# A change to a kernel

A Trainium2 kernel in Tile for eight cores. Each change is traced through the code before it is run; then its result is given, and at the end why.

## The reference

~~~python
import jax, jax.numpy as jnp
from jax import lax
import numpy as np
D_MODEL = 1024
BATCH = 1
SEQ = 1024
DEPTH = 1
CHUNK = 64
N_MEM = 256
HGRN_HEADS = 4
HGRN_DK = 128
HGRN_DV = 128
HGRN_QK = HGRN_HEADS * HGRN_DK
HGRN_WIDTH = HGRN_HEADS * HGRN_DV
SB_HEADS = 8
SB_HEAD_DIM = 64
SB_WIDTH = SB_HEADS * SB_HEAD_DIM
SB_BLOCK = 128
XATTN_HEADS = 4
XATTN_HEAD_DIM = D_MODEL // XATTN_HEADS
D_FF = ((8 * D_MODEL // 3 + 255) // 256) * 256
EPS = 1e-6
IN_SIZES = (HGRN_QK, HGRN_QK, HGRN_WIDTH, HGRN_WIDTH, SB_WIDTH, SB_WIDTH, SB_WIDTH)
IN_OFFSETS = tuple(int(v) for v in np.cumsum(IN_SIZES)[:-1])
D_IN = int(sum(IN_SIZES))
kernel_name = 'hybrid_hgrn2_stickbreaking_xattn_block'
def rms_norm(x, gain):
    xf = x.astype(jnp.float32)
    y = xf * lax.rsqrt(jnp.mean(xf * xf, axis=-1, keepdims=True) + EPS)
    return (y * gain.astype(jnp.float32)).astype(x.dtype)
def hgrn2_mixer(q, f_pre, i, g, lb, norm_gain):
    B, T, _ = q.shape
    nc = T // CHUNK
    f32 = jnp.float32
    lbf = lb.astype(f32)
    q = jax.nn.silu(q.astype(f32))
    f = lbf + (1.0 - lbf) * jax.nn.sigmoid(f_pre.astype(f32))
    k = 1.0 - f
    log_f = jnp.log(f)
    def to_chunks(t, d):
        return t.reshape(B, nc, CHUNK, HGRN_HEADS, d).transpose(1, 0, 3, 2, 4)
    qc = to_chunks(q, HGRN_DK)
    kc = to_chunks(k, HGRN_DK)
    lfc = to_chunks(log_f, HGRN_DK)
    vc = to_chunks(i.astype(f32), HGRN_DV)
    tri = jnp.tril(jnp.ones((CHUNK, CHUNK), dtype=bool))[:, :, None]
    def step(S, xs):
        q_c, k_c, lf_c, v_c = xs
        b = jnp.cumsum(lf_c, axis=-2)
        diff = b[:, :, :, None, :] - b[:, :, None, :, :]
        decay = jnp.where(tri, jnp.exp(jnp.where(tri, diff, 0.0)), 0.0)
        scores = jnp.einsum('bhtd,bhsd,bhtsd->bhts', q_c, k_c, decay)
        o = (jnp.einsum('bhts,bhsv->bhtv', scores, v_c)
             + jnp.einsum('bhtd,bhdv->bhtv', q_c * jnp.exp(b), S))
        b_last = b[:, :, -1:, :]
        S = (jnp.exp(b_last[:, :, 0, :])[..., None] * S
             + jnp.einsum('bhsd,bhsv->bhdv', k_c * jnp.exp(b_last - b), v_c))
        return S, o
    S0 = jnp.zeros((B, HGRN_HEADS, HGRN_DK, HGRN_DV), f32)
    _, o = lax.scan(step, S0, (qc, kc, lfc, vc))
    o = o.transpose(1, 0, 3, 2, 4).reshape(B, T, HGRN_HEADS, HGRN_DV)
    o = rms_norm(o, norm_gain.reshape(HGRN_HEADS, HGRN_DV)).reshape(B, T, HGRN_WIDTH)
    return (o * jax.nn.silu(g.astype(f32))).astype(g.dtype)
def stick_breaking_mixer(q, k, v):
    B, T, _ = q.shape
    f32 = jnp.float32
    nq = T // SB_BLOCK
    scale = SB_HEAD_DIM ** -0.5
    qh = q.astype(f32).reshape(B, T, SB_HEADS, SB_HEAD_DIM).transpose(0, 2, 1, 3)
    kh = k.astype(f32).reshape(B, T, SB_HEADS, SB_HEAD_DIM).transpose(0, 2, 1, 3)
    vh = v.astype(f32).reshape(B, T, SB_HEADS, SB_HEAD_DIM).transpose(0, 2, 1, 3)
    qb = qh.reshape(B, SB_HEADS, nq, SB_BLOCK, SB_HEAD_DIM).transpose(2, 0, 1, 3, 4)
    key_pos = jnp.arange(T)
    def block(args):
        q_blk, blk = args
        z = jnp.einsum('bhqd,bhkd->bhqk', q_blk, kh) * scale
        q_pos = blk * SB_BLOCK + jnp.arange(SB_BLOCK)
        causal = key_pos[None, :] < q_pos[:, None]
        log_rest = jnp.where(causal, jax.nn.log_sigmoid(-z), 0.0)
        between = lax.cumsum(log_rest, axis=3, reverse=True) - log_rest
        log_a = jax.nn.log_sigmoid(z) + between
        a = jnp.where(causal, jnp.exp(log_a), 0.0)
        return jnp.einsum('bhqk,bhkd->bhqd', a, vh)
    o = lax.map(block, (qb, jnp.arange(nq)))
    o = o.transpose(1, 0, 3, 2, 4).reshape(B, T, SB_WIDTH)
    return o.astype(q.dtype)
def cross_attention(h, m, w_q, w_kv, w_o):
    B, T, _ = h.shape
    f32 = jnp.float32
    q = (h @ w_q).reshape(B, T, XATTN_HEADS, XATTN_HEAD_DIM)
    k, v = jnp.split(m @ w_kv, 2, axis=-1)
    k = k.reshape(B, N_MEM, XATTN_HEADS, XATTN_HEAD_DIM)
    v = v.reshape(B, N_MEM, XATTN_HEADS, XATTN_HEAD_DIM)
    s = jnp.einsum('bthd,bnhd->bhtn', q.astype(f32), k.astype(f32)) * (XATTN_HEAD_DIM ** -0.5)
    p = jax.nn.softmax(s, axis=-1)
    o = jnp.einsum('bhtn,bnhd->bthd', p, v.astype(f32)).reshape(B, T, D_MODEL)
    return o.astype(h.dtype) @ w_o
def swiglu(h, w_in, w_out):
    gate, up = jnp.split(h @ w_in, 2, axis=-1)
    return (jax.nn.silu(gate) * up) @ w_out
def setup_float32(seed: int = 0) -> dict:
    key = jax.random.key(0)
    ks = jax.random.split(key, 20)
    def w(k, shape, fan_in):
        return jax.random.normal(k, shape, jnp.float32) * fan_in ** -0.5
    def gain(k, shape):
        return 1.0 + 0.02 * jax.random.normal(k, shape, jnp.float32)
    return dict(
        x=jax.random.normal(ks[0], (BATCH, SEQ, D_MODEL), jnp.float32),
        mem=jax.random.normal(ks[1], (BATCH, N_MEM, D_MODEL), jnp.float32),
        g_mix=gain(ks[2], (DEPTH, D_MODEL)),
        w_in=w(ks[3], (DEPTH, D_MODEL, D_IN), D_MODEL),
        lb_table=0.5 * jax.random.normal(ks[4], (DEPTH + 1, HGRN_QK), jnp.float32),
        g_hgrn=gain(ks[5], (DEPTH, HGRN_WIDTH)),
        w_gate=w(ks[6], (DEPTH, D_MODEL, 2 * D_MODEL), D_MODEL),
        w_proj_a=w(ks[7], (DEPTH, HGRN_WIDTH, D_MODEL), HGRN_WIDTH),
        w_proj_b=w(ks[8], (DEPTH, SB_WIDTH, D_MODEL), SB_WIDTH),
        w_out=w(ks[9], (DEPTH, D_MODEL, D_MODEL), D_MODEL),
        g_xattn=gain(ks[10], (DEPTH, D_MODEL)),
        g_mem=gain(ks[11], (DEPTH, D_MODEL)),
        w_xq=w(ks[12], (DEPTH, D_MODEL, D_MODEL), D_MODEL),
        w_xkv=w(ks[13], (DEPTH, D_MODEL, 2 * D_MODEL), D_MODEL),
        w_xo=w(ks[14], (DEPTH, D_MODEL, D_MODEL), D_MODEL),
        g_ffn=gain(ks[15], (DEPTH, D_MODEL)),
        w_ffn_in=w(ks[16], (DEPTH, D_MODEL, 2 * D_FF), D_MODEL),
        w_ffn_out=w(ks[17], (DEPTH, D_FF, D_MODEL), D_FF),
        g_final=gain(ks[18], (D_MODEL,)),
    )
def reference_float32(x, mem, g_mix, w_in, lb_table, g_hgrn, w_gate, w_proj_a, w_proj_b, w_out,
              g_xattn, g_mem, w_xq, w_xkv, w_xo, g_ffn, w_ffn_in, w_ffn_out, g_final):
    lb_all = jnp.cumsum(jax.nn.softmax(lb_table.astype(jnp.float32), axis=0), axis=0)
    for l in range(DEPTH):
        h = rms_norm(x, g_mix[l])
        q_a, f_a, i_a, o_a, q_b, k_b, v_b = jnp.split(h @ w_in[l], IN_OFFSETS, axis=-1)
        y_a = hgrn2_mixer(q_a, f_a, i_a, o_a, lb_all[l], g_hgrn[l])
        y_b = stick_breaking_mixer(q_b, k_b, v_b)
        gate_a, gate_b = jnp.split(jax.nn.sigmoid(h @ w_gate[l]), 2, axis=-1)
        merged = gate_a * (y_a @ w_proj_a[l]) + gate_b * (y_b @ w_proj_b[l])
        x = x + merged @ w_out[l]
        x = x + cross_attention(rms_norm(x, g_xattn[l]), rms_norm(mem, g_mem[l]),
                                w_xq[l], w_xkv[l], w_xo[l])
        x = x + swiglu(rms_norm(x, g_ffn[l]), w_ffn_in[l], w_ffn_out[l])
    return rms_norm(x, g_final)
_drawn_inputs = setup_float32
def setup_float32(seed=0):
    import zlib
    import numpy as np
    out = dict(_drawn_inputs(seed))
    spreads = {}
    factors = {'g_mix': 4.231,
     'lb_table': 2.915,
     'g_hgrn': 8.0,
     'g_xattn': 8.0,
     'g_mem': 8.0,
     'g_ffn': 14.431,
     'g_final': 8.453}
    for name, (base, spread) in spreads.items():
        noise = np.random.default_rng([zlib.crc32(name.encode()), seed]).standard_normal(out[name].shape)
        drawn = base * np.exp(spread * noise) if base else spread * noise
        out[name] = __import__('jax').numpy.asarray(drawn.astype(out[name].dtype))
    for name, factor in factors.items():
        out[name] = (out[name] * factor).astype(out[name].dtype)
    return out
def setup_inputs():
    return {k: jnp.asarray(v).astype(jnp.bfloat16) for k, v in setup_float32(0).items()}
def reference(**inputs):
    out = reference_float32(**{k: v.astype(jnp.float32) for k, v in inputs.items()})
    return jax.tree.map(lambda v: v.astype(jnp.bfloat16), out)
~~~

## The kernel

This version passes the check below. Parts that the changes do not touch are left out, as marked.

~~~python
import numpy as np
from concourse import mybir
import concourse.bass as bass
from concourse.libnrt import PhysicalAddress, get_dma_mask_from_physical, logical_to_physical_core_id
BF = mybir.dt.bfloat16
HF = mybir.dt.float16
F32 = mybir.dt.float32
U16 = mybir.dt.uint16
AF = mybir.ActivationFunctionType
ALU = mybir.AluOpType
AX = mybir.AxisListType
RG = [list(range(8))]
EPS = 1e-6
CORES = ("core_a", "core_b", "hbm")
def input_shard_spec():
    return {"w_gate": (None, None, CORES)}
def _consts():
    i = np.arange(128)
    eye = (i[:, None] == i[None, :]).astype(np.float32)
    later = -(i[:, None] >= i[None, :]).astype(np.float32)
    neg = -np.ones((128, 128), np.float32)
    pos = np.ones((128, 128), np.float32)
# ... lines 23 to 32 left out
def kernel(tc, ins, outs):
# ... lines 34 to 36 left out
    V, S, G, T = nc.vector, nc.scalar, nc.gpsimd, nc.tensor
# ... lines 38 to 41 left out
    def load(out, in_, eng=None, depth=4):
        d = (eng or nc.sync).dma_start(out=out, in_=in_)
        if len(window) >= depth:
            tc.add_manual_dep(d.ins, window[-depth].ins.name, sync_dep, reason="prefetch window")
        window.append(d)
        return d
    def after(a, b):
        tc.add_manual_dep(a.ins, b.ins.name, order_dep, reason="order")
        return a
# ... lines 51 to 55 left out
    ):
        rot = tc.sbuf_pool(name="rot", bufs=2)
        rp = rot.__enter__()
        def bank():
            return pp.tile([128, 512], F32, name="bank", tag="bank")
        def zbank():
            return pq.tile([128, 512], F32, name="zbank", tag="z")
        tables = []
        def table(*prev):
            t = S.preload_act_table_set("natural_log_exp_and_others")
            for p in prev:
                after(t, p)
            tables.append(t)
        def after_table(a):
            return after(a, tables[-1])
        table()
        def at(name, shape, dt, off):
            return wp.tile(shape, dt, name=name, offset=off)
        def c4(ap):
            return ap.rearrange("p (c t) -> p c t", t=128)
        x_sb = []
        xin = ins["x"][0]
        wi = ins["w_in"][0].rearrange("(k p) n -> p k n", p=128)
        def load_x(j):
            t = at("x%d" % j, [128, 1024], BF, 2048 * j)
            x_sb.append(t)
            return load(t[:], xin[j * 128:(j + 1) * 128, :], depth=8)
        def load_rows(w, nm, step):
            v = ins[nm][0].rearrange("(k p) n -> p k n", p=128)
            for k in range(0, v.shape[1], step):
                load(w[:, k:k + step, :], v[:, k:k + step, :])
        cb = kp.tile([128, 768], HF, name="cb")
        ident, later, neg, _, strict, fill = (cb[:, i * 128:(i + 1) * 128] for i in range(6))
        idb = kp.tile([128, 128], BF, name="idb")
        gr = kp.tile([32, 128], BF, name="gr")
        lr = kp.tile([2, 128], BF, name="lr")
        oneb = kp.tile([128, 128], BF, name="oneb")
# ... lines 93 to 97 left out
        def load_gain(i):
            nm = ("g_mix", "g_xattn", "g_mem", "g_ffn")[i]
            nc.sync.dma_start(out=gr[8 * i:8 * i + 8, :], in_=ins[nm][0].rearrange("(k p) -> k p", p=128))
        pid = nc.partition_id()
# ... lines 102 to 121 left out
        ghb = kp.tile([128, 128], BF, name="ghb")
        load(ghb[:], ins["g_hgrn"][0:1, bass.ds(head * 128, 128)].to_broadcast([128, 128]))
        cm = kp.tile([128, 1024], U16, name="cm")
        load(cm[:], cm_d[:])
        eps = kp.tile([128, 1], F32, name="eps")
        V.memset(eps[:], EPS)
        ones32 = kp.tile([128, 128], F32, name="ones32")
        V.memset(ones32[:], 1.0)
        pos_t = kp.tile([128, 128], HF, name="pos_t")
        V.memset(pos_t[:], 1.0)
        pos = pos_t[:]
        zo = kp.tile([128, 2], F32, name="zo")
        V.memset(zo[:, 0:1], 0.0)
        V.memset(zo[:, 1:2], 1.0)
        jm = kp.tile([128, 1], F32, name="jm")
        V.tensor_copy(jm[:], zo[:, bass.ds(half, 1)])
        ss = kp.tile([128, 10], F32, name="ss")
        rs = kp.tile([128, 10], F32, name="rs")
        V.memset(ss[:], 0.0)
        gain = kp.tile([128, 34], F32, name="gain")
        g_mix, g_xat, g_mem, g_ffn = (gain[:, 8 * i:8 * i + 8] for i in range(4))
        lbm = kp.tile([128, 1], F32, name="lbm")
        lbe = kp.tile([128, 2], F32, name="lbe")
        lbs = kp.tile([128, 1], F32, name="lbs")
        lb2 = kp.tile([128, 2], F32, name="lb2")
        nom = kp.tile([128, 1], F32, name="nom")
        gx16 = kp.tile([128, 8], F32, name="gx16")
        rs_own = kp.tile([128, 4], F32, name="rs_own")
        lb0, lb1 = lb2[:, 0:1], lb2[:, 1:2]
        def exchange(dst, src, pattern, repeat=False, stream=None):
            with tc.collective(replica_groups=RG, shared_outs=[dst], sems=1, stream=stream) as cc:
                (recv,) = cc.sems
                kw = {"repeat": pattern} if repeat else {"rearrange": pattern}
                inc = cc.remote_dma_broadcast_einops(dst, src, remote_sem=recv, **kw)
                cc.wait_inc(recv, inc, acquire=[dst])
                return cc.last_trigger
        A2A = "R p S f -> S p R f"
        ALL = "R p f -> S p R f"
        hT = at("hT", [128, 8, 1024], BF, 16384)
# ... lines 161 to 167 left out
        def scaled(dst, src, eng, g=None):
            g = g_mix if g is None else g
            return eng.tensor_tensor(dst, src, g.unsqueeze(2).to_broadcast(list(dst.shape)), op=ALU.mult)
        def turn(j):
            for g2 in range(2):
                tp = (pp if g2 else pq).tile([128, 4, 128], BF, name="tp", tag="bank" if g2 else "z")
                for k in range(4):
                    T.transpose(tp[:, k, :], x_sb[j][:, (g2 * 4 + k) * 128:(g2 * 4 + k + 1) * 128], idb[:])
                dst = hT[:, g2 * 4:g2 * 4 + 4, j * 128:(j + 1) * 128]
                if g2 == 0 or j in (5, 7):
                    V.tensor_copy(dst, tp[:])
                else:
                    S.activation(dst, tp[:], AF.Copy)
        gram = [None, None]
        def squares(j, eng):
            if eng is T:
                if j < 2:
                    gram[j] = pp.tile([128, 2, 128], F32, name="gram", tag="bank")
# ... lines 186 to 189 left out
                gd = rp.tile([128, 128], F32, name="gd", tag="sqc")
                V.scalar_tensor_tensor(gd[:], g_, 1.0, idb[:], op0=ALU.mult, op1=ALU.mult, accum_out=ss[:, j:j + 1])
            elif eng is S:
                sq = rp.tile([128, 1024], BF, name="sq", tag="hx")
                S.activation(sq[:], x_sb[j][:], AF.Square, accum_out=ss[:, j:j + 1])
            else:
                sq = rp.tile([128, 1024], BF, name="sqd", tag="sqd", bufs=1)
# ... lines 197 to 199 left out
        def rs_a(h4):
            c = slice(h4 * 4, h4 * 4 + 4)
            after_table(S.activation(rs[:, c], ss[:, c], AF.Ln, scale=1.0 / 1024, bias=eps[:]))
            r_ = S.activation(rs[:, c], rs[:, c], AF.Exp, scale=-0.5)
            dgs[h4] = rp.tile([128, 4, 128], HF, name="dg", tag="ma")
            V.tensor_tensor(dgs[h4][:], idb[:].unsqueeze(1).to_broadcast([128, 4, 128]),
                            rs[:, c].unsqueeze(2).to_broadcast([128, 4, 128]), op=ALU.mult)
            return r_
        def rs_b(h4):
            rb = bank()
            T.matmul(rb[:], pos, dgs[h4][:].rearrange("p a t -> p (a t)"), start=True, stop=True)
            S.activation(rsb[:, h4 * 512:h4 * 512 + 512], rb[:], AF.Copy)
        def sb_qk(hf):
            c = slice(hf * 512, hf * 512 + 512)
            qk = zbank()
            for k in range(8):
                T.matmul(qk[:], ws2[:, k, 0:128], hT[:, k, c], start=(k == 0), stop=(k == 7))
            return qk
        def qk_out(hf, qk):
            c = slice(hf * 512, hf * 512 + 512)
            V.scalar_tensor_tensor(qT[:, c], qk[0:64, :], 0.125, rsb[0:64, c], op0=ALU.mult, op1=ALU.mult)
            V.tensor_tensor(kT[:, c], qk[64:128, :], rsb[64:128, c], op=ALU.mult)
        def sb_v(hf):
            vb = zbank()
            for j in range(4):
                for k in range(8):
                    T.matmul(vb[:, j * 64:(j + 1) * 64], hT[:, k, (hf * 4 + j) * 128:(hf * 4 + j + 1) * 128],
                             ws2[:, k, 128:192], start=(k == 0), stop=(k == 7))
            return vb
        def v_out(hf, vb):
            V.tensor_tensor(vv[:, hf * 4:hf * 4 + 4, :], vb[:, 0:256].rearrange("p (j d) -> p j d", d=64),
                            rs[:, hf * 4:hf * 4 + 4].unsqueeze(2).to_broadcast([128, 4, 64]), op=ALU.mult)
        snd_g = kp.tile([128, 8, 2, 128], HF, name="snd_g", tag="x2")
        gbs = {}
        def gates(hf, i, k0=0, k1=8):
            gb = gbs[hf, i] = gbs.get((hf, i)) or bank()
            for k in range(k0, k1):
                T.matmul(gb[:], wg2[:, k, i * 128:(i + 1) * 128], hT[:, k, hf * 512:hf * 512 + 512],
                         start=(k == 0), stop=(k == 7))
        def gates_out(hf, i):
            S.activation(snd_g[:, hf * 4:hf * 4 + 4, i, :], c4(gbs[hf, i][:]), AF.Copy)
        EN = mybir.EngineType
# ... lines 242 to 246 left out
        gp = pq.tile([128, 34], BF, name="gp", tag="z")
# ... lines 248 to 283 left out
        v_out(1, vb1)
        V.tensor_copy(rs_own[:], rs[:, bass.ds(half * 4, 4)])
        V.reciprocal(lbs[:], lbs[:])
        V.tensor_scalar_mul(lb2[:], lbe[:], lbs[:])
        V.tensor_scalar_mul(nom[:], lb2[:, 1:2], -1.0)
        scaled(wh2[2][:], wh[2][:], G)
        V.tensor_scalar_mul(gx16[:], g_xat, 1.0 / 16)
        mem_sb = at("mem_sb", [128, 2, 1024], BF, 7168)
        w_kv = at("w_kv", [128, 8, 2, 128], BF, 67584)
        load(mem_sb[:], ins["mem"][0].rearrange("(a p) d -> p a d", p=128))
        wkv_v = ins["w_xkv"][0].rearrange("(k p) (b n) -> p k b n", p=128, b=2)
        for b in range(2):
            load(w_kv[:, :, b, :], wkv_v[:, :, b, bass.ds(pid * 128, 128)])
        x_own = kp.tile([128, 1024], BF, name="x_own", tag="t2")
        load(x_own[:], xin[bass.ds(pid * 128, 128), :])
        w_pa = at("w_pa", [128, 4, 1024], BF, 122880)
        w_pb = at("w_pb", [128, 4, 1024], BF, 131072)
        load_rows(w_pa, "w_proj_a", 1)
        load_rows(w_pb, "w_proj_b", 1)
        fp, qp, ip = bank(), bank(), bank()
        def h_cols(dst, i):
            for k in range(8):
                T.matmul(dst[:], wh2[i][:, k, :], hT[:, k, bass.ds(half * 512, 512)], start=(k == 0), stop=(k == 7))
        def h_rows(dst, i):
            for c in range(4):
                h_rows_of(dst, i, c)
        def h_rows_of(dst, i, c):
            for k in range(8):
                T.matmul(dst[:, c * 128:(c + 1) * 128], hT[:, k, bass.ds(half * 512 + c * 128, 128)], wh2[i][:, k, :],
                         start=(k == 0), stop=(k == 7))
# ... lines 314 to 335 left out
        def soft(fn, *deps):
            for d_ in (last_rs, lbx):
                after(fn, d_)
            softs.append(fn)
        def piece(n):
            kb, hf, q0, q1 = order[n]
            W = q1 - q0
# ... lines 343 to 355 left out
        def running(n):
            kb, hf, q0, q1, W, diag, lbf, old = pieces[n]
            if old is None or kb == 0:
                return
            t = sums[n]
            o0 = old[1] - q0
            V.tensor_tensor(t[:, o0:W], lbf[:, o0:W], old[0][:], op=ALU.add)
            if o0:
                V.tensor_copy(t[:, 0:o0], lbf[:, 0:o0])
        sums = {}
        def piece_(n):
            piece(n)
            sums[n] = tot[order[n][1]][0] if order[n][0] > 0 else None
# ... lines 369 to 397 left out
        A = at("A", [128, 4, 128], HF, 12288)
# ... lines 399 to 408 left out
        def t_f32(name):
            if name == "dv0":
                return at(name, [128, 512], F32, 109056)
            if name == "dl":
                return at(name, [128, 512], F32, 102912)
            return wp.tile([128, 512], F32, name=name, tag="dl", bufs=3, offset=49152)
        def t_hf(name):
            return wp.tile([128, 512], HF, name=name, tag="el", bufs=5, offset=2048)
        dvs, evs, zts, sps = {}, {}, {}, {}
        MS = (64, 32, 16, 8, 4, 2, 1, 0)
        def pairs(ap, m):
            return c4(ap).rearrange("p c (n two m) -> p c n two m", two=2, m=m)
        def diffs(li, E):
            m = MS[li]
            dvs[li] = t_f32("dv" if li else "dv0")
            b5 = b[:].rearrange("p (n two m) -> p n two m", two=2, m=m)
            d5 = dvs[li][:].rearrange("p (n two m) -> p n two m", two=2, m=m)
            ref = b5[:, :, 0, m - 1:m].to_broadcast([128, 256 // m, m])
            E.tensor_tensor(d5[:, :, 0, :], ref, b5[:, :, 0, :], op=ALU.subtract)
            E.tensor_tensor(d5[:, :, 1, :], b5[:, :, 1, :], ref, op=ALU.subtract)
        def decays(li):
            evs[li] = t_hf("ev")
            after_table(S.activation(evs[li][:], dvs[li][:], AF.Exp))
        def operands(li):
            m = MS[li]
            zts[li] = wp.tile([128, 512], HF, name="zt", tag="zt", bufs=2, offset=13312)
            for i0, o in ((0, kh), (1, qh)):
                V.tensor_tensor(pairs(zts[li][:], m)[:, :, :, i0, :], pairs(evs[li][:], m)[:, :, :, i0, :],
                                o[:].rearrange("p c (n two m) -> p c n two m", two=2, m=m)[:, :, :, i0, :], op=ALU.mult)
        def level(li):
            sps[li] = bank()
            for c in range(4):
                cc_ = slice(c * 128, (c + 1) * 128)
                l_, r_ = (zts[li][:, cc_], zts[li][:, cc_]) if MS[li] else (kh[:, c, :], qh[:, c, :])
                T.matmul(sps[li][:, cc_], l_, r_, start=True, stop=True)
        def keep_level(li):
            if li < 2:
                m = MS[li]
                for r in range(0, 128, 2 * m):
                    S.copy(A[r:r + m, :, r + m:r + 2 * m], c4(sps[li][:])[r:r + m, :, r + m:r + 2 * m])
                return
            mk = cm[:, li * 128:(li + 1) * 128].unsqueeze(1).to_broadcast([128, 4, 128])
            V.copy_predicated(A[:], mk, c4(sps[li][:]))
# ... lines 452 to 455 left out
        def logits(n):
            kb, hf, q0, q1, W, diag, lbf, old = pieces[n]
            pz = pzs[n] = zbank()
            T.matmul(pz[:, 0:W], kT[:, kb * 128:(kb + 1) * 128], qT[:, q0:q1], start=True, stop=False)
            if old is not None:
                T.matmul(pz[:, old[1] - q0:W], neg, old[0][:], start=False, stop=False, skip_group_check=True)
            if diag:
                T.matmul(pz[:, 0:128], ident, fill, start=False, stop=False, skip_group_check=True)
            T.matmul(pz[:, 0:W], later, lbf[:], start=False, stop=True)
        def weights(n):
            W = pieces[n][4]
            aws[n] = wp.tile([128, 512], HF, name="aw", tag="aw", bufs=2, offset=119136)
            exps.append(after_table(S.activation(aws[n][:, 0:W], pzs[n][:, 0:W], AF.Exp)))
        def values(n):
            kb, hf, q0, q1, W, diag, lbf, old = pieces[n]
            T.matmul(oacc[hf][0:64, q0 - 512 * hf:q1 - 512 * hf], vv[:, kb, :], aws[n][:, 0:W],
                     start=first[hf], stop=(kb == 0), skip_group_check=True)
            first[hf] = False
# ... lines 474 to 510 left out
        tk2 = pp.tile([128, 4, 128], HF, name="tk2", tag="bank")
# ... lines 512 to 563 left out
        gate = kp.tile([128, 16, 128], HF, name="gate")
        exchange(gate[:].rearrange("p (r i) t -> p r (i t)", i=2), snd_g[:].rearrange("p s i t -> p s (i t)"),
                 A2A, stream="gate")
        values(4)
        level(6)
        level(7)
        logits(6)
        qb_op = G.tensor_tensor(qb[:], c4(eb[:]), qh[:], op=ALU.mult)
        w_kv2 = w_kv[:].bitcast(HF).rearrange("p k b n -> p k (b n)")
        for k in range(0, 8, 4):
            after(scaled(w_kv2[:, k:k + 4, :], w_kv[:, k:k + 4].rearrange("p k b n -> p k (b n)"), G, g_mem[:, k:k + 4]), qb_op)
        weights(5)
        after_table(S.activation(spg[:], gn[:], AF.Exp, scale=-1.0))
        after_table(S.activation(spg[:], spg[:], AF.Ln, bias=ones32[:, 0:1]))
        after_table(S.activation(spg[:], spg[:], AF.Exp, scale=-1.0))
        G.tensor_tensor(gs[:], c4(gn[:]), c4(spg[:]), op=ALU.mult)
        G.tensor_tensor(gs[:], gs[:], ghb[:].unsqueeze(1).to_broadcast([128, 4, 128]), op=ALU.mult)
        values(5)
        weights(6)
# ... lines 583 to 598 left out
        oss = kp.tile([128, 4], F32, name="oss")
        ors = kp.tile([128, 4], F32, name="ors")
        for c in range(4):
            osq = rp.tile([128, 128], BF, name="osq", tag="osq")
# ... lines 603 to 615 left out
        ty = pp.tile([128, 4, 128], HF, name="ty", tag="bank")
# ... lines 617 to 624 left out
        w_q = at("w_q", [128, 8, 1024], BF, 32768)
        load_rows(w_o, "w_out", 1)
        load_rows(w_q, "w_xq", 1)
        w_qv = w_q[:].bitcast(HF)
        mT = kp.tile([128, 8, 256], BF, name="mT")
        for a in range(2):
            for g2 in range(2):
                tm = (pp if g2 else pq).tile([128, 4, 128], BF, name="tm", tag="bank" if g2 else "z")
# ... lines 633 to 635 left out
        for a in range(2):
            sq = rp.tile([128, 1024], BF, name="sq", tag="hx")
# ... lines 638 to 643 left out
        rs_row = kp.tile([128, 128], HF, name="rs_row")
        V.tensor_copy(rs_row[:], rsb[:, bass.ds(pid * 128, 128)])
        def gate_in(a):
            gv = gate[:, a * 8:a * 8 + 8, :]
            V.tensor_tensor(gv, gv, rs_row[:].unsqueeze(1).to_broadcast([128, 8, 128]), op=ALU.mult)
        dgm = rp.tile([128, 2, 128], HF, name="dgm", tag="ma")
# ... lines 650 to 663 left out
        rcv_yb = kp.tile([64, 8, 128], HF, name="rcv_yb", tag="t4")
        yb_sent = exchange(rcv_yb[:], snd_yb[:], A2A, stream="yb")
        yaT = kp.tile([128, 4, 128], HF, name="yaT")
# ... lines 667 to 674 left out
        def load_in(u, off):
            n = min(4, 22 - 4 * u)
            wi_ = at("f_in%d" % u, [128, 8, 2, n * 128], BF, off)
            st_ = 2 if u < 2 else 4
            for b_ in range(2):
                for k in range(0, 8, st_):
                    load(wi_[:, k:k + st_, b_, :], fv[:, k:k + st_, b_, u * 512:u * 512 + n * 128])
            ffn.append([n, wi_, None])
        def load_out(u, off):
            n = ffn[u][0]
            wo_ = ffn[u][2] = at("f_out%d" % u, [128, n, 1024], BF, off)
            for i in range(n):
                d = load(wo_[:, i, :], fo[:, 4 * u + i, :])
                if u == 0 and i == 0:
                    tc.add_manual_dep(d.ins, yb_sent.ins.name, sync_dep, reason="exchange first")
# ... lines 690 to 693 left out
        rsm = rp.tile([128, 256], F32, name="rsm", tag="sqc")
# ... lines 695 to 702 left out
        snd_kv = kp.tile([128, 512], HF, name="snd_kv")
# ... lines 704 to 707 left out
        def gate_on(a):
            gv = gate[:, a * 8:a * 8 + 8, :]
            sg = S.activation(gv, gv, AF.Sigmoid)
            after(sg, sig_table)
            return sg
# ... lines 713 to 715 left out
        ybT = kp.tile([128, 4, 128], HF, name="ybT")
# ... lines 717 to 719 left out
        def proj(w, kn, rhs, between=None):
            bk = [bank(), zbank()]
            kh_ = kn // 2
            for h2_ in range(2):
                for n in range(8):
                    for k in range(h2_ * kh_, h2_ * kh_ + kh_):
                        T.matmul(bk[n // 4][:, (n % 4) * 128:(n % 4 + 1) * 128], w[:, k, n * 128:(n + 1) * 128],
                                 rhs[:, k, :], start=(k == 0 and n % 4 == 0), stop=(k == kn - 1),
                                 skip_group_check=True)
                    if h2_ == 1 and n % 4 == 3:
                        yield n // 4, slice(n // 4 * 4, n // 4 * 4 + 4), c4(bk[n // 4][:])
                if h2_ == 0 and between:
                    between()
        mT2 = rp.tile([128, 8, 128], HF, name="mT2", tag="mT2", bufs=1)
        mb = rp.tile([128, 8, 128], HF, name="mb", tag="mb", bufs=1)
        for g2, sl, p in proj(w_pa, 4, yaT):
            V.tensor_tensor(mb[:, sl, :], p, gate[:, sl, :], op=ALU.mult)
        for g2, sl, p in proj(w_pb, 4, ybT):
            ma = rp.tile([128, 4, 128], HF, name="ma", tag="ma")
            V.tensor_tensor(ma[:], p, gate[:, 8 + g2 * 4:12 + g2 * 4, :], op=ALU.mult)
            V.tensor_tensor(mT2[:, sl, :], ma[:], mb[:, sl, :], op=ALU.add)
        tx = pp.tile([128, 8, 128], BF, name="tx", tag="bank")
        for k in range(8):
            T.transpose(tx[:, k, :], x_own[:, k * 128:(k + 1) * 128], idb[:])
        xT = kp.tile([128, 8, 128], BF, name="xT")
        S.activation(xT[:], tx[:], AF.Copy)
        for k in range(4, 8):
            V.tensor_scalar_mul(w_qv[:, k, :], w_q[:, k, :], gx16[:, k:k + 1])
        load_out(0, 88576)
        load_in(1, 96768)
        load_out(1, 113152)
        class Norm:
            def __init__(self, column=False):
                self.ssp = zbank()
                self.n = 1 if column else 128
                self.rs = rp.tile([128, self.n], F32, name="rsc", tag="rsc%d" % self.n)
                self.sq = []
            def square(self, xs):
                sq = rp.tile([128, 4, 128], BF, name="sqc", tag="sqc")
                S.activation(sq[:], xs, AF.Square)
                self.sq.append(sq)
            def total(self):
                for i in range(8):
                    sq = self.sq[i // 4][:, i % 4, :]
                    l_, r_ = (sq, pos[:, 0:1]) if self.n == 1 else (pos, sq)
                    T.matmul(self.ssp[:, 0:self.n], l_, r_, start=(i == 0), stop=(i == 7))
                after_table(S.activation(self.rs[:], self.ssp[:, 0:self.n], AF.Ln, scale=1.0 / 1024, bias=eps[:]))
                after_table(S.activation(self.rs[:], self.rs[:], AF.Exp, scale=-0.5))
            def all(self, n):
                return self.rs[:].unsqueeze(1).to_broadcast([128, n, 128])
        def residual(src, old, oldg, g, x_, xg_, nrm):
            for g2, sl, p in src:
                for i in range(4):
                    n = g2 * 4 + i
                    V.scalar_tensor_tensor(xg_[:, n, :], p[:, i, :], g[:, n:n + 1], oldg[:, n, :], op0=ALU.mult, op1=ALU.add)
                V.tensor_tensor(x_[:, sl, :], p, old[:, sl, :], op=ALU.add)
                nrm.square(x_[:, sl, :])
        x1 = at("x1", [128, 8, 128], F32, 0)
        x1h = kp.tile([128, 8, 128], HF, name="x1h", tag="t2")
        n2 = Norm(True)
        x1p = []
        for g2, sl, p in proj(w_o, 8, mT2):
            V.tensor_tensor(x1h[:, sl, :], p, xT[:, sl, :], op=ALU.add)
            n2.square(x1h[:, sl, :])
            x1p.append((sl, p))
        for sl, p in x1p:
            V.tensor_tensor(x1[:, sl, :], p, xT[:, sl, :], op=ALU.add)
        x1f = kp.tile([128, 8, 128], F32, name="x1f", tag="xg")
        G.tensor_tensor(x1f[:], x1[:], g_ffn.unsqueeze(2).to_broadcast([128, 8, 128]), op=ALU.mult)
        qx = at("qx", [128, 8, 128], HF, 4096)
        pr = rp.tile([128, 4, 256], HF, name="pr", tag="mT2", bufs=1)
        mx = kp.tile([128, 4], F32, name="mx")
        sm = kp.tile([128, 4], F32, name="sm")
        pT = kp.tile([128, 4, 2, 128], HF, name="pT", tag="t4")
        oT = at("oT", [128, 8, 128], HF, 6144)
        qbk = [zbank(), zbank()]
        scs = []
        def part(bk, w, rhs, g2, kh_, ns=range(4)):
            for n in ns:
                for k in range(kh_ * 4, kh_ * 4 + 4):
                    T.matmul(bk[g2][:, n * 128:(n + 1) * 128], w[:, k, (g2 * 4 + n) * 128:(g2 * 4 + n + 1) * 128],
                             rhs[:, k, :], start=(k == 0 and n == 0), stop=(k == 7), skip_group_check=True)
        def q_out(g2):
            S.copy(qx[:, g2 * 4:g2 * 4 + 4, :], c4(qbk[g2][:]))
        def score(hd):
            scs.append((zbank if hd == 1 else bank)())
            sc = scs[hd][:, 0:256]
            for kk in range(2):
                T.matmul(sc, qx[:, 2 * hd + kk, :], kv[:, 2 * hd + kk, 0:256], start=(kk == 0), stop=(kk == 1))
        def divide(hd):
            h1 = slice(hd, hd + 1)
            V.reciprocal(sm[:, h1], sm[:, h1])
            V.tensor_scalar_mul(pr[:, hd, :], pr[:, hd, :], sm[:, h1])
        def turn_back(g2):
            tpp = pq.tile([128, 4, 128], HF, name="tpp", tag="z")
            for i in range(2):
                for nb in range(2):
                    T.transpose(tpp[:, i * 2 + nb, :], pr[:, g2 * 2 + i, nb * 128:(nb + 1) * 128], ident)
            (S.copy if g2 else V.tensor_copy)(pT[:, g2 * 2:g2 * 2 + 2, :, :].rearrange("p a b t -> p (a b) t"), tpp[:])
        def heads_out(g2):
            op4 = bank()
            for i in range(4):
                mm = g2 * 4 + i
                for nb in range(2):
                    T.matmul(op4[:, i * 128:(i + 1) * 128], kv[:, mm, 256 + nb * 128:384 + nb * 128], pT[:, mm // 2, nb, :],
                             start=(nb == 0), stop=(nb == 1))
            V.tensor_copy(oT[:, g2 * 4:g2 * 4 + 4, :], c4(op4[:]))
        part(qbk, w_qv, x1h, 0, 0)
        part(qbk, w_qv, x1h, 0, 1)
        q_out(0)
        n2.total()
        part(qbk, w_qv, x1h, 1, 0, (0, 1))
        score(0)
        score(1)
        part(qbk, w_qv, x1h, 1, 0, (2, 3))
        part(qbk, w_qv, x1h, 1, 1)
        def peak(hd):
            h1 = slice(hd, hd + 1)
            V.tensor_reduce(mx[:, h1], scs[hd][:, 0:256], axis=AX.X, op=ALU.max,
                            negate=True)
            V.tensor_scalar_mul(mx[:, h1], mx[:, h1], n2.rs[:])
        def spread(hd):
            h1 = slice(hd, hd + 1)
            after_table(S.activation(pr[:, hd, :], scs[hd][:, 0:256], AF.Exp, bias=mx[:, h1],
                                     scale=n2.rs[:], accum_out=sm[:, h1]))
        peak(0)
        spread(0)
        peak(1)
        spread(1)
        divide(0)
        divide(1)
        q_out(1)
        turn_back(0)
        score(2)
        score(3)
        peak(2)
        spread(2)
        peak(3)
        spread(3)
        heads_out(0)
        divide(2)
# ... lines 861 to 863 left out
        xbk = [zbank(), zbank()]
        part(xbk, w_xo, oT, 0, 0)
        turn_back(1)
        part(xbk, w_xo, oT, 1, 0, (0, 1))
        heads_out(1)
        part(xbk, w_xo, oT, 1, 0, (2, 3))
        def xo_out():
            for g2 in range(2):
                part(xbk, w_xo, oT, g2, 1)
                yield g2, slice(g2 * 4, g2 * 4 + 4), c4(xbk[g2][:])
        load_in(3, 32768)
        load_out(3, 131072)
        load_in(4, 72192)
        x2 = kp.tile([128, 8, 128], F32, name="x2", tag="x2")
        x2g = kp.tile([128, 8, 128], HF, name="x2g")
        x2b = kp.tile([128, 8, 128], HF, name="x2b", tag="t4")
        n3 = Norm()
        residual(xo_out(), x1, x1f, g_ffn, x2, x2g, n3)
        load_in(5, 16384)
        load_out(4, 8192)
        load_out(5, 65536)
        gfb = kp.tile([128, 1024], BF, name="gfb")
        load(gfb[:], ins["g_final"][:].unsqueeze(0).to_broadcast([128, 1024]))
        h3 = kp.tile([128, 8, 128], HF, name="h3", tag="t2")
        yacc = [zbank(), zbank()]
        gbk, hids = {}, {}
        def f_in(u, steps):
            n, wi_, _ = ffn[u]
            if u not in gbk:
                gbk[u] = (bank(), zbank())
            for kk, bsel in steps:
                dst = gbk[u][bsel]
                for i in range(n):
                    for k in range(kk * 4, kk * 4 + 4):
                        T.matmul(dst[:, i * 128:(i + 1) * 128], wi_[:, k, bsel, i * 128:(i + 1) * 128],
                                 (x2g if u == 0 else h3)[:, k, :], start=(k == 0 and i == 0), stop=(k == 7),
                                 skip_group_check=True)
        def glu(u):
            w_ = ffn[u][0] * 128
            gb, ub = gbk[u]
            sl_ = rp.tile([128, 512], HF, name="silu", tag="silu")
            hids[u] = rp.tile([128, 512], BF, name="hid", tag="hid")
            if u == 0:
                gsc = rp.tile([128, 512], F32, name="gsc", tag="hx")
                usc = rp.tile([128, 512], F32, name="usc", tag="hx")
                V.tensor_tensor(c4(gsc[:]), c4(gb[:]), n3.all(4), op=ALU.mult)
                V.tensor_tensor(c4(usc[:]), c4(ub[:]), n3.all(4), op=ALU.mult)
                gb, ub = gsc, usc
            silu = S.activation(sl_[:, 0:w_], gb[:, 0:w_], AF.Silu)
            V.tensor_tensor(hids[u][:, 0:w_], sl_[:, 0:w_], ub[:, 0:w_], op=ALU.mult)
            return silu
        def f_out(u):
            n, _, wo_ = ffn[u]
            for c in range(2):
                for i in range(n):
                    T.matmul(yacc[c][:], hids[u][:, i * 128:(i + 1) * 128], wo_[:, i, c * 512:(c + 1) * 512],
                             start=False, stop=(u == 5 and i == n - 1), skip_group_check=True)
        f_in(0, ((0, 0), (0, 1), (1, 0)))
        n3.total()
        f_in(0, ((1, 1),))
        for g2 in range(2):
            sl = slice(g2 * 4, g2 * 4 + 4)
            G.tensor_copy(x2b[:, sl, :], x2[:, sl, :])
            V.tensor_tensor(h3[:, sl, :], x2g[:, sl, :], n3.all(4), op=ALU.mult)
        for k in range(8):
            T.matmul(yacc[k // 4][:, k % 4 * 128:(k % 4 + 1) * 128], x2b[:, k, :], ident, start=(k % 4 == 0), stop=False,
                     skip_group_check=True)
        glu(0)
        every = [wp.tile([128, 7, 512], BF, name="every%d" % c, offset=49152 + 7168 * c) for c in range(2)]
        straight = ((0, 0), (1, 0), (0, 1), (1, 1))
        for u in range(1, 6):
            f_in(u, straight)
            last_silu = glu(u)
            f_out(u - 1)
        f_out(5)
        for e in every:
            G.memset(e[:], 0.0)
        table(last_silu)
        fss = kp.tile([128, 2], F32, name="fss")
        frs = kp.tile([128, 1], F32, name="frs")
        feps = kp.tile([128, 1], F32, name="feps")
        for c in range(2):
            fsq = rp.tile([128, 512], BF, name="fsq", tag="sqc")
            S.activation(fsq[:], yacc[c][:], AF.Square, accum_out=fss[:, c:c + 1])
        V.tensor_scalar(feps[:], fss[:, 0:1], 1.0 / 1024, EPS, op0=ALU.mult, op1=ALU.add)
        after_table(S.activation(frs[:], fss[:, 1:2], AF.Ln, scale=1.0 / 1024, bias=feps[:]))
        after_table(S.activation(frs[:], frs[:], AF.Exp, scale=-0.5))
        out_v = outs[0][0].rearrange("(r p) d -> p r d", p=128)
        yos, cols = [], [slice(0, 512), slice(512, 1024)]
        for c in range(2):
            yo = kp.tile([128, 512], BF, name="yo%d" % c, tag="yo%d" % c)
            V.scalar_tensor_tensor(yo[:], yacc[c][:], frs[:], gfb[:, cols[c]], op0=ALU.mult, op1=ALU.mult)
            yos.append(yo)
        with tc.collective(replica_groups=RG, shared_outs=[e[:] for e in every], sems=2, stream="out") as cc:
            for arm in tc.SwitchCoreId([mybir.EngineType.Pool]):
                rank = arm.logical % 8
                first_ = arm.logical - rank
                to = [logical_to_physical_core_id(first_ + r, arm.node_id_4, trn_type="TRN2") for r in range(8)]
                masks = [get_dma_mask_from_physical(to[r], to[0]) for r in range(8)]
                if rank:
                    pa = PhysicalAddress.from_phys(to[0])
                    for c in range(2):
                        cc.remote_dma(every[c][:, rank - 1, :], yos[c][:], remote_sem=cc.sems[c], pid=pa.pnc,
                                      routing_id=pa.rid, dma_engine_mask=masks[rank])
                else:
                    cc.wait_entry_barrier(synchronizes=[e[:] for e in every])
                    for c in range(2):
                        cc.wait_inc(cc.sems[c], sum(m.bit_count() for m in masks[1:]), acquire=[every[c][:]])
        for c in range(2):
            nc.sync.dma_start(out=out_v[:, 0, cols[c]], in_=yos[c][:])
        for c in range(2):
            nc.sync.dma_start(out=out_v[:, 1:8, cols[c]], in_=every[c][:])
        hand.__exit__(None, None, None)
        rot.__exit__(None, None, None)
~~~

## The check

Each version is built for the chip and then run in the instruction-level simulator with its race detector on. The run must end, and the outputs must be finite and agree with the reference within bounds. A version can fail by a data race, a semaphore race, a deadlock, NaN or inf, wrong values, a read of memory that it has not written, or a refusal by the build. The simulator fills memory that was never written with NaN and refuses most reads of bytes that still belong to an earlier tile. Tile gives a tile its slot at its first write; tiles of one tag take their slots in the order in which the code first writes them, while other ready work may be reordered; a deadlock over slots is found when the kernel is built. The race detector takes semaphore waits and drains, with what follows from them, as order. Queue order serves between TensorE's matmuls and transposes, except in the row-tile case below; on another engine it does not order a compute instruction's write after an earlier compute instruction's read, whatever the distance. It also counts as data races, when nothing orders them, two engines on one PSUM bank and 32-partition quadrant, reads included; two matmuls from different row tiles of one tiling mode into one bank and quadrant; and two Pool instructions in which different Q7 cores both read or both write the same 16 partitions, the cores being counted from each operand's start partition. A wait on an engine's compute instruction covers its earlier compute instructions. Most reads of SBUF or PSUM bytes last written under another tensor's name are refused, padding included.

## Change 1, to the kernel above

~~~diff
--- before.py
+++ after.py
@@ -294,8 +294,6 @@
         wkv_v = ins["w_xkv"][0].rearrange("(k p) (b n) -> p k b n", p=128, b=2)
         for b in range(2):
             load(w_kv[:, :, b, :], wkv_v[:, :, b, bass.ds(pid * 128, 128)])
-        x_own = kp.tile([128, 1024], BF, name="x_own", tag="t2")
-        load(x_own[:], xin[bass.ds(pid * 128, 128), :])
         w_pa = at("w_pa", [128, 4, 1024], BF, 122880)
         w_pb = at("w_pb", [128, 4, 1024], BF, 131072)
         load_rows(w_pa, "w_proj_a", 1)
@@ -569,6 +567,8 @@
         level(7)
         logits(6)
         qb_op = G.tensor_tensor(qb[:], c4(eb[:]), qh[:], op=ALU.mult)
+        xT = kp.tile([128, 8, 128], BF, name="xT")
+        after(G.tensor_copy(xT[:], hT[:, :, bass.ds(pid * 128, 128)]), qb_op)
         w_kv2 = w_kv[:].bitcast(HF).rearrange("p k b n -> p k (b n)")
         for k in range(0, 8, 4):
             after(scaled(w_kv2[:, k:k + 4, :], w_kv[:, k:k + 4].rearrange("p k b n -> p k (b n)"), G, g_mem[:, k:k + 4]), qb_op)
@@ -738,13 +738,6 @@
             ma = rp.tile([128, 4, 128], HF, name="ma", tag="ma")
             V.tensor_tensor(ma[:], p, gate[:, 8 + g2 * 4:12 + g2 * 4, :], op=ALU.mult)
             V.tensor_tensor(mT2[:, sl, :], ma[:], mb[:, sl, :], op=ALU.add)
-        tx = pp.tile([128, 8, 128], BF, name="tx", tag="bank")
-        for k in range(8):
-            T.transpose(tx[:, k, :], x_own[:, k * 128:(k + 1) * 128], idb[:])
-        xT = kp.tile([128, 8, 128], BF, name="xT")
-        S.activation(xT[:], tx[:], AF.Copy)
-        for k in range(4, 8):
-            V.tensor_scalar_mul(w_qv[:, k, :], w_q[:, k, :], gx16[:, k:k + 1])
         load_out(0, 88576)
         load_in(1, 96768)
         load_out(1, 113152)
@@ -774,18 +767,13 @@
                     V.scalar_tensor_tensor(xg_[:, n, :], p[:, i, :], g[:, n:n + 1], oldg[:, n, :], op0=ALU.mult, op1=ALU.add)
                 V.tensor_tensor(x_[:, sl, :], p, old[:, sl, :], op=ALU.add)
                 nrm.square(x_[:, sl, :])
-        x1 = at("x1", [128, 8, 128], F32, 0)
         x1h = kp.tile([128, 8, 128], HF, name="x1h", tag="t2")
         n2 = Norm(True)
-        x1p = []
         for g2, sl, p in proj(w_o, 8, mT2):
             V.tensor_tensor(x1h[:, sl, :], p, xT[:, sl, :], op=ALU.add)
             n2.square(x1h[:, sl, :])
-            x1p.append((sl, p))
-        for sl, p in x1p:
-            V.tensor_tensor(x1[:, sl, :], p, xT[:, sl, :], op=ALU.add)
         x1f = kp.tile([128, 8, 128], F32, name="x1f", tag="xg")
-        G.tensor_tensor(x1f[:], x1[:], g_ffn.unsqueeze(2).to_broadcast([128, 8, 128]), op=ALU.mult)
+        G.tensor_tensor(x1f[:], x1h[:], g_ffn.unsqueeze(2).to_broadcast([128, 8, 128]), op=ALU.mult)
         qx = at("qx", [128, 8, 128], HF, 4096)
         pr = rp.tile([128, 4, 256], HF, name="pr", tag="mT2", bufs=1)
         mx = kp.tile([128, 4], F32, name="mx")
@@ -799,8 +787,9 @@
                 for k in range(kh_ * 4, kh_ * 4 + 4):
                     T.matmul(bk[g2][:, n * 128:(n + 1) * 128], w[:, k, (g2 * 4 + n) * 128:(g2 * 4 + n + 1) * 128],
                              rhs[:, k, :], start=(k == 0 and n == 0), stop=(k == 7), skip_group_check=True)
-        def q_out(g2):
-            S.copy(qx[:, g2 * 4:g2 * 4 + 4, :], c4(qbk[g2][:]))
+        def q_out(hd):
+            m_ = slice(hd * 2, hd * 2 + 2)
+            (V.tensor_copy if hd % 2 else S.copy)(qx[:, m_, :], c4(qbk[hd // 2][:])[:, hd % 2 * 2:hd % 2 * 2 + 2, :])
         def score(hd):
             scs.append((zbank if hd == 1 else bank)())
             sc = scs[hd][:, 0:256]
@@ -824,15 +813,6 @@
                     T.matmul(op4[:, i * 128:(i + 1) * 128], kv[:, mm, 256 + nb * 128:384 + nb * 128], pT[:, mm // 2, nb, :],
                              start=(nb == 0), stop=(nb == 1))
             V.tensor_copy(oT[:, g2 * 4:g2 * 4 + 4, :], c4(op4[:]))
-        part(qbk, w_qv, x1h, 0, 0)
-        part(qbk, w_qv, x1h, 0, 1)
-        q_out(0)
-        n2.total()
-        part(qbk, w_qv, x1h, 1, 0, (0, 1))
-        score(0)
-        score(1)
-        part(qbk, w_qv, x1h, 1, 0, (2, 3))
-        part(qbk, w_qv, x1h, 1, 1)
         def peak(hd):
             h1 = slice(hd, hd + 1)
             V.tensor_reduce(mx[:, h1], scs[hd][:, 0:256], axis=AX.X, op=ALU.max,
@@ -842,18 +822,32 @@
             h1 = slice(hd, hd + 1)
             after_table(S.activation(pr[:, hd, :], scs[hd][:, 0:256], AF.Exp, bias=mx[:, h1],
                                      scale=n2.rs[:], accum_out=sm[:, h1]))
+        lo, hi = (0, 1), (2, 3)
+        part(qbk, w_qv, x1h, 0, 0)
+        part(qbk, w_qv, x1h, 0, 1, lo)
+        q_out(0)
+        part(qbk, w_qv, x1h, 0, 1, hi)
+        n2.total()
+        score(0)
+        q_out(1)
         peak(0)
         spread(0)
+        part(qbk, w_qv, x1h, 1, 0, lo)
+        score(1)
         peak(1)
         spread(1)
         divide(0)
+        part(qbk, w_qv, x1h, 1, 1, lo)
+        q_out(2)
+        part(qbk, w_qv, x1h, 1, 0, hi)
+        score(2)
         divide(1)
-        q_out(1)
+        part(qbk, w_qv, x1h, 1, 1, hi)
         turn_back(0)
-        score(2)
-        score(3)
+        q_out(3)
         peak(2)
         spread(2)
+        score(3)
         peak(3)
         spread(3)
         heads_out(0)
@@ -874,17 +868,16 @@
         load_in(3, 32768)
         load_out(3, 131072)
         load_in(4, 72192)
-        x2 = kp.tile([128, 8, 128], F32, name="x2", tag="x2")
         x2g = kp.tile([128, 8, 128], HF, name="x2g")
-        x2b = kp.tile([128, 8, 128], HF, name="x2b", tag="t4")
+        x2b = kp.tile([128, 8, 128], HF, name="x2b", tag="x2")
         n3 = Norm()
-        residual(xo_out(), x1, x1f, g_ffn, x2, x2g, n3)
+        residual(xo_out(), x1h, x1f, g_ffn, x2b, x2g, n3)
         load_in(5, 16384)
         load_out(4, 8192)
         load_out(5, 65536)
         gfb = kp.tile([128, 1024], BF, name="gfb")
         load(gfb[:], ins["g_final"][:].unsqueeze(0).to_broadcast([128, 1024]))
-        h3 = kp.tile([128, 8, 128], HF, name="h3", tag="t2")
+        h3 = kp.tile([128, 8, 128], HF, name="h3", tag="t4")
         yacc = [zbank(), zbank()]
         gbk, hids = {}, {}
         def f_in(u, steps):
@@ -923,13 +916,13 @@
         f_in(0, ((1, 1),))
         for g2 in range(2):
             sl = slice(g2 * 4, g2 * 4 + 4)
-            G.tensor_copy(x2b[:, sl, :], x2[:, sl, :])
             V.tensor_tensor(h3[:, sl, :], x2g[:, sl, :], n3.all(4), op=ALU.mult)
         for k in range(8):
             T.matmul(yacc[k // 4][:, k % 4 * 128:(k % 4 + 1) * 128], x2b[:, k, :], ident, start=(k % 4 == 0), stop=False,
                      skip_group_check=True)
         glu(0)
-        every = [wp.tile([128, 7, 512], BF, name="every%d" % c, offset=49152 + 7168 * c) for c in range(2)]
+        every = [wp.tile([128, 7, w_], BF, name="every%d" % c, offset=49152 + o_)
+                 for c, (w_, o_) in enumerate(((256, 0), (256, 3584), (512, 7168)))]
         straight = ((0, 0), (1, 0), (0, 1), (1, 1))
         for u in range(1, 6):
             f_in(u, straight)
@@ -949,12 +942,15 @@
         after_table(S.activation(frs[:], fss[:, 1:2], AF.Ln, scale=1.0 / 1024, bias=feps[:]))
         after_table(S.activation(frs[:], frs[:], AF.Exp, scale=-0.5))
         out_v = outs[0][0].rearrange("(r p) d -> p r d", p=128)
-        yos, cols = [], [slice(0, 512), slice(512, 1024)]
-        for c in range(2):
-            yo = kp.tile([128, 512], BF, name="yo%d" % c, tag="yo%d" % c)
-            V.scalar_tensor_tensor(yo[:], yacc[c][:], frs[:], gfb[:, cols[c]], op0=ALU.mult, op1=ALU.mult)
+        yos, cols = [], [slice(0, 256), slice(256, 512), slice(512, 1024)]
+        for c, cs in enumerate(cols):
+            w_ = cs.stop - cs.start
+            yo = kp.tile([128, w_], BF, name="yo%d" % c, tag="yo%d" % c)
+            lo_ = cs.start % 512
+            V.scalar_tensor_tensor(yo[:], yacc[cs.start // 512][:, lo_:lo_ + w_], frs[:], gfb[:, cs], op0=ALU.mult,
+                                   op1=ALU.mult)
             yos.append(yo)
-        with tc.collective(replica_groups=RG, shared_outs=[e[:] for e in every], sems=2, stream="out") as cc:
+        with tc.collective(replica_groups=RG, shared_outs=[e[:] for e in every], sems=3, stream="out") as cc:
             for arm in tc.SwitchCoreId([mybir.EngineType.Pool]):
                 rank = arm.logical % 8
                 first_ = arm.logical - rank
@@ -962,16 +958,16 @@
                 masks = [get_dma_mask_from_physical(to[r], to[0]) for r in range(8)]
                 if rank:
                     pa = PhysicalAddress.from_phys(to[0])
-                    for c in range(2):
+                    for c in range(3):
                         cc.remote_dma(every[c][:, rank - 1, :], yos[c][:], remote_sem=cc.sems[c], pid=pa.pnc,
                                       routing_id=pa.rid, dma_engine_mask=masks[rank])
                 else:
                     cc.wait_entry_barrier(synchronizes=[e[:] for e in every])
-                    for c in range(2):
+                    for c in range(3):
                         cc.wait_inc(cc.sems[c], sum(m.bit_count() for m in masks[1:]), acquire=[every[c][:]])
-        for c in range(2):
+        for c in range(3):
             nc.sync.dma_start(out=out_v[:, 0, cols[c]], in_=yos[c][:])
-        for c in range(2):
+        for c in range(3):
             nc.sync.dma_start(out=out_v[:, 1:8, cols[c]], in_=every[c][:])
         hand.__exit__(None, None, None)
         rot.__exit__(None, None, None)
~~~

### Trace

1. The diff, hunk by hunk.
 - `x_own` (tag t2) and its load go.
 - `xT` is now written by a Pool `tensor_copy` from `hT` at `pid * 128`, after `qb_op`.
 - The `tx` transposes, the ScalarE copy into `xT` and the loop `for k in range(4, 8)` writing `w_qv` go.
 - `x1` (F32, offset 0) goes, with the `x1p` loop; `x1f` reads `x1h`.
 - `q_out` works per head, alternating ScalarE and VectorE.
 - The score and softmax schedule is reordered, `part` taking `lo` and `hi`.
 - `x2` goes; `x2b` takes tag x2, `h3` takes tag t4, `residual` reads `x1h` and writes `x2b`, and the Pool cast goes.
 - `every`, `yos`, `cols` and the semaphores go from two to three.

2. `xT`: does `hT` hold the right values? `turn` transposes `x_sb[j]` and copies to `hT[:, k, j*128...]` with no gain or norm, since `scaled` acts on weights and `rs`/`rsb` on results. So `hT[:, :, pid*128 : +128]` is x transposed for the core's own 128 rows, in BF, as the removed transposes gave. For pid 0 the columns are 0..127, for pid 3 384..511, for pid 7 896..1023, inside 1024. Both operands are SBUF, which Pool may use. All 128 partitions start at 0, so each Q7 core stays on its own 16. `hT` occupies bytes 16384..32767; the printed tiles before this point (`A` at 12288, `zt` 13312..15359, `el` 2048..7167, `dl` from 49152) stay clear of it. Left-out tiles at those offsets cannot be judged. `f_in5` at 16384 is written later and Tile makes it wait for this read.

3. Tags. Does dropping `x_own` break t2? `x1h` still takes t2 and its last reader is now `residual`. `h3`, formerly next on t2, moves to t4 behind `rcv_yb` and `pT`; `pT`'s last reader is `heads_out(1)`, issued before `xo_out`, and `h3` is written after `n3.total()`, so its slot is free without waiting on anything behind it. `x2b` follows `snd_g` on x2 (2048 bytes in a 4096-byte slot), and `snd_g` was consumed by the gate exchange, long finished. No cycle.

4. Precision of `x1h` and `x2b`: the residual base becomes fp16, with 11 significant bits; the old code already cast `x2` to fp16 for the identity matmul. The error is about 2^-11 relative, below the bf16 output's step.

5. The removed loop. The old line was `V.tensor_scalar_mul(w_qv[:, k, :], w_q[:, k, :], gx16[:, k:k + 1])` for k = 4..7. `w_qv = w_q[:].bitcast(HF)` is the same bytes. `load_rows(w_q, "w_xq", 1)` puts bf16 bits in all eight k rows. `part` reads `w[:, k, ...]` with `w = w_qv` for `k in range(kh_*4, kh_*4+4)`: `kh_ = 0` gives k = 0..3, `kh_ = 1` gives k = 4..7. Who now converts k = 4..7? No added line in the diff writes `w_qv`. Could an unshown line convert them already? The removed loop read `w_q` rows 4..7 as BF and wrote them in place; if an earlier line had already turned them into fp16, that version would have read fp16 bits as bf16 and failed, yet it passes. The later left-out lines (861 to 863) stand after all four `part(qbk, ...)` calls. So rows 4..7 stay raw bf16. The conversion of rows 0..3 is in lines left out and is unaffected.

6. What does TensorE then compute? A weight of 0.03 is bf16 with exponent field 122: 0 01111010 mmmmmmm. As fp16 the exponent field is 01111, scale 2^0, and the mantissa is 010mmmmmmm, so it reads as roughly 1.25 to 1.37. The intended value is 0.03 · g/16, with g about 8, near 0.015. Rows 4..7 thus enter near 80 times too large, nearly sign-only, and without their gain. No NaN arises: an fp16 exponent of 31 needs a bf16 magnitude of at least about 2^121.

7. Does the query stay finite? Over 512 rows of magnitude about 1.3 with `x1h` of a few units, q is of order 100, far under 65504 in `qx`. Scores of order 10^4 in fp32 have their maximum subtracted through `bias=mx` (negated max times `n2.rs`), so `Exp` has arguments at most about 0 and the sum is at least about 1. Everything remains finite.

8. Is the effect visible? With gains of 8, correct logits have a spread of tens, so the softmax is sharp; a query dominated by the wrong half picks other memory rows. The values v carry the factor-8 `g_mem`, so the attention output changes on the scale of x itself, and the final norm does not cancel it.

9. New schedule: can it deadlock or collide earlier? z first writes run `qbk[0]`, `ssp`, `qbk[1]`, score 1, as before. PE order: part(0,0), part(0,1,lo), hi, total, score 0, part(1,0,lo), score 1, part(1,1,lo), part(1,0,hi), score 2, part(1,1,hi), turn_back(0), score 3. Score 1 needs `q_out(1)` on VectorE, which needs only hi; score 2 needs `q_out(2)` on ScalarE, behind `spread(1)`, which needs score 1; score 3 needs `q_out(3)`, behind divide(1) and the tpp copy. All point backwards. `start` is true only at k = 0, n = 0 of each bank, which clears the whole bank's bits; hi at n = 2 then overwrites on first touch, as the Trainium skill's PSUM page states for a matmul without `first_mm` on a clear bit. `q_out(0)` reads columns 0..255 while hi writes 256..511 of the same bank; Tile serialises that cross-engine pair within one tensor. Closed.

10. Output pieces: 7·256·2 = 3584 bytes at 49152, the same at 52736, 7·512·2 = 7168 at 56320, ending at 63488 as before. Columns 0..255, 256..511 and 512..1023 come from `yacc[0]` at 0, `yacc[0]` at 256, `yacc[1]` at 0. Each of three semaphores gets the full mask sum and its own `wait_inc`. All seven slots per piece are written by ranks 1..7. Consistent.

11. Weighing: orders, slots, banks and semaphores hold on the printed lines. The missing fp16 conversion and gain for rows 4..7 of `w_q` is met on every schedule and raises no read fault, the bytes being written under the same tensor. The expected failure is finite but wrong output. The residual doubt lies in unseen placements over `hT`.

Verdict before the run: it gives wrong values (chance of passing: 4 in 100).

### Result

The version gave wrong values.

~~~text
AssertionError: relative error 7.928809e-01 > 2e-2
assert 0.7928809025982724 < 0.02
~~~

## Trying a fix

Step 5 found it: relative error 0.793 against the bound 0.02 fits rows 4..7 of `w_q` reaching `part` through `w_qv` as raw bf16 bits without `gx16`. The repair must scale and convert each row once, after its load and before `part(qbk, w_qv, x1h, 0, 1, lo)`.

~~~diff
--- before.py
+++ after.py
@@ -739,4 +739,6 @@
             V.tensor_tensor(ma[:], p, gate[:, 8 + g2 * 4:12 + g2 * 4, :], op=ALU.mult)
             V.tensor_tensor(mT2[:, sl, :], ma[:], mb[:, sl, :], op=ALU.add)
+        for k in range(4, 8):
+            V.tensor_scalar_mul(w_qv[:, k, :], w_q[:, k, :], gx16[:, k:k + 1])
         load_out(0, 88576)
         load_in(1, 96768)
~~~

The loop stands where the passing version had it, so all four rows are fp16 and carry their gain before any query matmul reads them. It adds no tile and no semaphore, and only VectorE work that the passing version also had. What remains is a second value fault hidden by the first, in `xT`, the fp16 residual or the three output pieces; the first run reached the comparison, which makes a race or deadlock unlikely. Chance of passing: 93 in 100.

The patched version passed the check.

The run confirms that restoring the conversion and gain of `w_q` rows 4..7 brings the outputs within bounds; the patched version was not run on a chip. The patch cures the fault and adds the data order that the conversion needs. It gives up the removal of this loop and keeps the rest of the change, the removal of the `tx` transposes in the same hunk included. Those parts passed together; none was tested alone.

## Why change 1 failed

The deciding rule comes from the code: `w_q[:].bitcast(HF)` converts nothing, so a row is fp16 only after an instruction has written it through that view. Before the change, the loop's `V.tensor_scalar_mul` line, run for k = 4 to 7, supplied both the conversion and the gain of these rows, and Tile ordered them ahead of the matmuls that read those bytes. A chip would be harmed too: the bits and the matmul operands are the same there (not run).

The trace in hindsight. The verdict was right. Step 5 decided it: "No added line in the diff writes `w_qv`", with rows 4..7 read by every `kh_ = 1` call. Step 6 is false in its exponent field: 0.03 is 1.92 · 2^-6, so the field is 121, and the bits 0 01111001 1110110 read as fp16 give exponent field 15, so 2^0, and a mantissa of 0011110110, about 1.24. Field 122, with 1.25 to about 1.37, begins at weights of 0.03125. The conclusion stands: 0.03 · 8/16 is 0.015, so the weight is about 83 times too large. Step 5 miscounts in "all four `part(qbk, ...)` calls": there are seven, four of them with `kh_ = 1`, and lines 861 to 863 do stand after all of them. Step 9's order of TensorE calls matches the diff. The patched version keeps the rest of the change and passes, so the doubts over `hT` placement, tags t2, t4 and x2, the schedule and the three output pieces led to no failure in the check. Steps 2 and 5 rested partly on left-out lines; step 2 said so outright, and step 5 inferred from the passing version.

To carry over. When a change removes a block that builds one value, check each statement in it for a second job: an in-place conversion through a bitcast view must keep a writer before the matmul that reads the view.
